# A change to a kernel

A Trainium2 kernel in raw Bass. Each change is traced through the code before it is run; then its result is given, and at the end why.

## The inputs

From the reference program:

~~~python
D_MODEL = 1024
BATCH = 1
SEQ = 256
DEPTH = 1
PLE_DIM = 256
HEAD_DIM = 64
D_MIX = D_MODEL
SB_HEADS = D_MIX // 2 // HEAD_DIM
RET_HEADS = D_MIX // 2 // HEAD_DIM
SB_WIDTH = SB_HEADS * HEAD_DIM
RET_WIDTH = RET_HEADS * HEAD_DIM
D_IN = 3 * SB_WIDTH + 4 * RET_WIDTH
Q_BLOCK = 128
RET_CHUNK = 128
ROPE_BASE = 10000.0
N_EXPERTS = 32
TOP_K = 4
D_EXPERT = D_MODEL
SWIGLU_LIMIT = 7.0
SWIGLU_ALPHA = 1.702
MOE_BLOCK = 128
EPS = 1e-6
GRID_W = 64
N_Q_HEADS = 8
N_KV_HEADS = 2
Q_PER_KV = N_Q_HEADS // N_KV_HEADS
ATTN_WIDTH = N_Q_HEADS * HEAD_DIM
KV_WIDTH = N_KV_HEADS * HEAD_DIM
ROPE_THETA = 10000.0
AXIAL_DIM = HEAD_DIM // 2
SSD_D_INNER = D_MODEL
SSD_HEADDIM = 64
SSD_HEADS = SSD_D_INNER // SSD_HEADDIM
SSD_GROUPS = 2
SSD_HEADS_PER_GROUP = SSD_HEADS // SSD_GROUPS
SSD_STATE = 128
CONV_K = 5
CHUNK = 128
CONV_CH = SSD_D_INNER + 2 * SSD_GROUPS * SSD_STATE
N_BRANCH = 2
D_FF = ((8 * D_MODEL // 3 + 255) // 256) * 256
D_IN_PROJ = sum(IN_SPLITS)
def setup_inputs(seed=0):
    out = dict(first_inputs(seed))
    for name, value in second_inputs(seed + 1).items():
        if name != "x":
            out[name + "_2"] = value
    return out
def setup_inputs(seed=0):
    import zlib
    import numpy as np
    out = dict(_drawn_inputs(seed))
    spreads = {}
    factors = {'sb_q_gain': 2.984,
     'b_up_gate': 4.549,
     'b_down': 5.169,
     'g_ple_norm': 8.0,
     'q_norm_2': 8.0,
     'k_norm_2': 8.0,
     'conv_b_2': 2.752}
    for name, (base, spread) in spreads.items():
        noise = np.random.default_rng([zlib.crc32(name.encode()), seed]).standard_normal(out[name].shape)
        drawn = base * np.exp(spread * noise) if base else spread * noise
        out[name] = __import__('jax').numpy.asarray(drawn.astype(out[name].dtype))
    for name, factor in factors.items():
        out[name] = (out[name] * factor).astype(out[name].dtype)
    return out
~~~

## The kernel

This version passes the check below. Parts that the changes do not touch are left out, as marked.

~~~python
from contextlib import ExitStack
import numpy as np
import concourse.bass as bass
from concourse import mybir
F32 = mybir.dt.float32
F32R = mybir.dt.float32r
I32 = mybir.dt.int32
U32 = mybir.dt.uint32
ALU = mybir.AluOpType
ACT = mybir.ActivationFunctionType
AX = mybir.AxisListType
P = 128
T = 256
NTB = T // P
D = 1024
KC = D // P
HD = 64
NH = 8
NSEG = 7
SEG_ORDER = (0, 1, 3, 2, 4, 5, 6)
E = 32
# ... lines 22 to 24 left out
GROUP = 4
NGROUP = E // GROUP
PAD = E + 2 * GROUP
# ... lines 28 to 34 left out
EXPERT_SLOT = (1, 2, 3, 4, 5, 0, 6, 7, 8, 9, 10, 11)
PER_EXPERT = 12
CONVK = 5
CC = 12
SSDH = 16
C_ID = 0
C_EPS = P
C_EARLY = P + 2
C_LE, C_GE, C_LT, C_GT, C_ONE = (C_EARLY + i * P for i in range(5))
C_SBM = C_EARLY + 5 * P
C_DM = C_SBM + 3 * P
# ... lines 46 to 55 stand in the diff
NVEC = V_CB + CC
B_SBQ, B_SBK, B_RQ, B_RK, B_Q2, B_K2 = (i * HD for i in range(6))
B_GG = 6 * HD
B_GB = B_GG + 512
B_RT = B_GB + 512
# ... lines 61 to 67 stand in the diff
PI2_C = float(2 * np.pi - PI2_A - np.float64(np.float32(2 * np.pi - PI2_A)))
ROUND = 12582912.0
PI_IN = 3.1415925
def constants():
    c = np.zeros((P, NCONST), np.float32)
# ... lines 73 to 84 left out
    for h in range(NH):
        at = C_DM + h * 2 * P
        diff = (col - row).astype(np.float64)
        c[:, at:at + P] = np.where(diff >= 0, np.exp(log_g[h] * np.maximum(diff, 0)), 0) * HD ** -0.5
        c[:, at + P:at + 2 * P] = np.exp(log_g[h] * (diff + P)) * HD ** -0.5
    for p in range(PASSES):
        c[:, C_SLOT + p * P:C_SLOT + (p + 1) * P] = CAP * p + col % CAP
    c[:, C_EXP:C_EXP + E] = np.arange(E)
# ... lines 93 to 103 stand in the diff
def build_program(nc, a, out):
    w_in, w_out, w_up, w_down_e = a["w_in"][0], a["w_out"][0], a["w_up_gate"][0], a["w_down"][0]
    w_in2 = a["w_in_2"][0]
    pieces, number = [], {}
    def piece(name, src, chunks, width):
        number[name] = len(pieces)
        pieces.append((src.rearrange("(k p) n -> p k n", p=P), chunks, width))
    def column_groups(tag, w, col0, groups):
        for g in range(groups):
            for half in range(2):
                piece((tag, g, half), w[half * 512:(half + 1) * 512, col0 + g * 512:col0 + (g + 1) * 512], 4, 512)
    for g in SEG_ORDER:
        for half in range(2):
            piece(("in", g, half), w_in[half * 512:(half + 1) * 512, g * 512:(g + 1) * 512], 4, 512)
    for half in range(2):
        for g in range(2):
            piece(("out", g, half), w_out[half * 512:(half + 1) * 512, g * 512:(g + 1) * 512], 4, 512)
    piece("router", a["w_router"][0], KC, E)
    before_experts = len(pieces)
    ROUNDS = E + (PASSES - 1) * E
    base_c = before_experts + PER_EXPERT * ROUNDS
# ... lines 125 to 135 stand in the diff
        piece(("attn_proj", g), a["w_attn_proj_2"][0][:, g * 512:(g + 1) * 512], 4, 512)
    column_groups("ssd_proj", a["w_ssd_proj_2"][0], 0, 2)
    column_groups("out2", a["w_out_2"][0], 0, 2)
    w_gu = a["w_gate_up_2"][0]
# ... lines 140 to 144 left out
    place = {k: n if n < late else n - late + base_c for k, n in number.items()}
# ... lines 146 to 150 left out
        before = sum(1 for k in keys if raw_slot(k) == s and number[k] <= number[key])
# ... lines 152 to 154 left out
    with ExitStack() as ctx:
        def sb(name, cols, dt=F32, parts=P):
            return ctx.enter_context(nc.sbuf_tensor(name, [parts, cols], dt))
        sems = {}
        def sem(name):
            return sems[name]
        names = ("consts consts_late vecs gains x_in0 x_in1 late_in post2_in w_used dve_step act_step vecT_ps vecT "
# ... lines 162 to 168 left out
                 "qk2 qk2T_ps qk2T s_ps s_max p_exp pT2_ps pT2 o_ps att attT_ps attT gate2 "
                 "xs_ps xs cb_ps cb z_sb segments e_ps e_exp w_ssd y_ssd across y_mul mixed mixT_ps mixT_high mixT post1_in "
                 "post_sd x4 silu_f ffn_act out_stored done").split()
        for n in names:
# ... lines 173 to 179 stand in the diff
        rope = sb("rope", 128)
        stat = sb("stat", 128)
        slot_of = sb("slot_of", 2 * PAD)
        gate_of = sb("gate_of", 2 * PAD)
        pos_i = sb("pos_i", 2, I32)
        top_i = sb("top_i", 16, U32)
# ... lines 186 to 191 stand in the diff
        ident = cc(C_ID)
        def area(at, n, parts=P):
            return arena[0:parts, at:at + n]
        def t3(ap, b):
            return ap.rearrange("p (b n) -> p b n", b=b)
        def banks(b, n):
            return PS[:, b:b + n, :].rearrange("p b n -> p (b n)")
        def parts_at(name, byte, cols):
            return nc.alloc_sbuf_tensor_at(name, [P, cols], F32R, offset=byte)[:, :]
        def pair(name, at_high, at_low, cols):
            return (parts_at(name + "_h", arena_byte + 4 * at_high, cols), parts_at(name + "_l", arena_byte + 4 * at_low, cols))
        X = area(0, 2048)
        XN = area(2048, 2048)
        XNT = pair("XNT", 4096, 6144, 2048)
# ... lines 206 to 212 left out
        TMP = area(2048, 1024)
# ... lines 214 to 231 left out
        LGT = area(20544, 256, E)
        flag_f = area(20800, 100, 1)
        PIN = area(20992, 512)
        PT = pair("PT", 21504, 22016, 512)
# ... lines 236 to 245 stand in the diff
        AEX = area(17968 + 64 * 5, 32)
        PE_ = area(2048, 1024)
        PTS = area(3072, 1024)
        ATT = area(14384, 1024)
# ... lines 250 to 256 stand in the diff
        UNIT = [area(8192 + 1024 * j, 1024) for j in range(3)]
        XDT = [area(13360 + 512 * j, 512) for j in range(2)]
        XOFF = [area(6144 + 512 * j, 512) for j in range(4)]
# ... lines 260 to 270 left out
        def size(key):
            _, chunks, width = pieces[number[key]]
            return chunks * width
        def split_view(key):
            _, chunks, width = pieces[number[key]]
# ... lines 276 to 278 left out
            def link(ins):
                n[0] += 1
                ins.then_inc(sem(name), 1)
                eng.wait_ge(sem(name), n[0])
            return link, n
        def bcast(ap, mid):
            return ap.unsqueeze(1).to_broadcast([ap.shape[0], mid, ap.shape[1]])
        def spread_last(ap, n):
# ... lines 287 to 293 stand in the diff
        GAINS = [(B_SBQ, "sb_q_gain"), (B_SBK, "sb_k_gain"), (B_RQ, "ret_q_gain"), (B_RK, "ret_k_gain"),
# ... lines 295 to 300 stand in the diff
            def load(key):
                n = number[key]
                if n >= RAW:
                    sp.wait_ge(sem("w_low"), n - RAW + 1)
                fetch(key)
            def fetch(key):
                src, chunks, width = pieces[number[key]]
                s = raw_slot(key)
                sp.dma_start(slot(s)[:, 0:chunks * width].rearrange("p (k n) -> p k n", k=chunks), src).then_inc(landed[s], 16)
            for tb in range(NTB):
                sp.dma_start(X[:, tb * D:(tb + 1) * D], a["x"][0, tb * P:(tb + 1) * P, :]).then_inc(sem(("x_in0", "x_in1")[tb]), 16)
            for key in keys[:3]:
                load(key)
            sp.dma_start(pos_i[:, :], a["positions"].rearrange("o (b p) -> p (o b)", p=P),
                         allow_slow_non_contiguous=True).then_inc(sem("gains"), 16)
# ... lines 316 to 324 stand in the diff
                dst = slot(EXPERT_SLOT[j])
                if j < KC:
                    src = w_up[e, j * P:(j + 1) * P, :]
                else:
                    dst = dst.rearrange("p (k n) -> p k n", k=2)
                    src = w_down_e[e, (j - KC) * 256:(j - KC + 1) * 256, :].rearrange("(k p) n -> p k n", p=P)
                sp.dma_start(dst, src).then_inc(landed[EXPERT_SLOT[j]], 16)
            def expert_loads(e, turn):
                for j in range(PER_EXPERT):
                    sp.wait_ge(sem("w_used"), turn * PER_EXPERT + (before_experts - PER_EXPERT + j + 1))
                    expert_load(e, j)
            for j, s in enumerate(EXPERT_SLOT):
                if s < RAW:
                    sp.wait_ge(sem("w_low"), max(n for n in range(late) if n % RAW == s) + 1)
                else:
                    sp.wait_ge(sem("w_used"), before_experts)
# ... lines 341 to 343 left out
            sp.wait_ge(sem("flags"), 1)
            any_more = sp.value_load(flag_i[0:1, 96:97])
            with sp.If(any_more > 0):
                with sp.Fori(0, PASSES - 1) as p:
                    with sp.Fori(0, E) as e:
                        more = sp.value_load(flag_i[0:1, bass.ds(p * E + e, 1)])
                        with sp.If(more > 0):
                            expert_loads(e, p * E + e + E)
                            sp.wait_ge(sem("w_used"), (p * E + e) * PER_EXPERT + (before_experts + PER_EXPERT * (E + 1)))
                            sp.sem_inc(sem("pass_end"), 1)
                        with sp.Else():
                            sp.wait_ge(sem("w_used"), (p * E + e) * PER_EXPERT + (before_experts + PER_EXPERT * E))
# ... lines 356 to 360 left out
                    sp.wait_ge(sem("w_used"), before_experts + PER_EXPERT * (ROUNDS - 1) + j + 1)
# ... lines 362 to 364 left out
                    sp.wait_ge(sem("w_used"), before_experts + PER_EXPERT * (E - 1) + j + 1)
# ... lines 366 to 376 left out
        def _(pe):
# ... lines 378 to 407 left out
            def half_group(tag, g, half, lhs, bank_of, first=0, last=7, first_rows=False):
                key = (tag, g, half) if half is not None else (tag, g)
                arrived(key)
                w = split_view(key)
                h = half or 0
                for tb in range(NTB):
                    for k in range(4):
                        c = h * 4 + k
                        if tb == 0:
                            need_chunk(c)
                        ins = product(PS[:, bank_of(tb), :], [x[:, c * 256 + tb * P:c * 256 + (tb + 1) * P] for x in lhs],
                                      [x[:, k, :] for x in w], start=c == first, stop=c == last)
                    if tb == 0 and first_rows:
                        ins.then_inc(sem("first_rows"), 1)
                ins.then_inc(sem("w_used"), 1)
# ... lines 423 to 431 left out
                ins.then_inc(sem("w_used"), 1)
            def narrow_rows(key, bank):
                arrived(key)
                w = split_view(key)
                for k in range(KC):
                    need_chunk(k)
                    ins = product(PS[0:E, bank, 0:256], [x[:, k, :] for x in w],
                                  [x[:, k * 256:(k + 1) * 256] for x in XNT], start=k == 0, stop=k == KC - 1)
                ins.then_inc(sem("w_used"), 1)
            def narrow_transposes(src, bank, signal):
                for tb in range(NTB):
                    ins = nc.tensor.transpose(PS[:, bank, 256 + tb * E:256 + (tb + 1) * E], src[:, tb * P:(tb + 1) * P], cst[0:E, C_ID:C_ID + E])
                ins.then_inc(sem(signal), 1)
            def token_rows(key, bank, width):
                arrived(key)
                w = split_view(key)
                for tb in range(NTB):
                    for k in range(KC):
                        ins = product(PS[:, bank, tb * width:(tb + 1) * width],
                                      [x[:, k * 256 + tb * P:k * 256 + (tb + 1) * P] for x in XNT],
                                      [x[:, k, :] for x in w], start=k == 0, stop=k == KC - 1)
                ins.then_inc(sem("w_used"), 1)
            pe.wait_ge(sem("consts"), 16)
# ... lines 455 to 459 left out
            def seg(g, half):
                at = SEG_ORDER.index(g)
# ... lines 462 to 502 left out
            pe.wait_ge(sem("consts_late"), 16)
# ... lines 504 to 563 left out
            pe.wait_ge(sem("gates"), 1)
# ... lines 565 to 596 left out
                ins.then_inc(sem("w_used"), 1)
# ... lines 598 to 612 left out
                    ins.then_inc(sem("w_used"), 1)
# ... lines 614 to 627 left out
            pe.wait_ge(sem("late_in"), 96)
# ... lines 629 to 681 left out
                            pe.sem_inc(sem("w_used"), PER_EXPERT)
# ... lines 683 to 689 left out
                pe.sem_inc(sem("w_used"), PER_EXPERT * (PASSES - 1) * E)
# ... lines 691 to 710 left out
                                      [x[:, k, n * 512:(n + 1) * 512] for x in w], start=k == 0, stop=k == 1)
                if tb == 0:
                    ins.then_inc(sem("first_rows"), 1)
# ... lines 714 to 756 stand in the diff
                for i in range(4):
                    h = h0 + i
                    r = 64 * (h % 2)
                    ins = nc.tensor.matmul(PS[:, i % 2, (i // 2) * 256:(i // 2) * 256 + 256],
# ... lines 761 to 792 stand in the diff
                for tb in range(NTB):
                    ins = nc.tensor.transpose(PS[:, 2 * tb + c // 4, (c % 4) * P:(c % 4 + 1) * P],
                                              XBT[:, c, tb * P:(tb + 1) * P], ident)
# ... lines 796 to 798 left out
            pe.wait_ge(sem("gate2"), 4)
# ... lines 800 to 804 left out
            def exponents(v):
# ... lines 806 to 809 left out
                nc.tensor.matmul(PS[:, 4 + v % 2, :], cc(C_LT), UNIT[v % 3][:, 512:1024], start=False, stop=True).then_inc(sem("e_ps"), 1)
# ... lines 811 to 832 left out
            for v in range(len(UNITS)):
                if v in FILL:
                    g, half = divmod(FILL.index(v), 2)
# ... lines 836 to 877 left out
                ins.then_inc(sem("w_used"), 1)
        @block.scalar
        def _(act):
            link, _n = chain(act, "act_step")
            eps = cc(C_EPS, 1)
            act.dma_start(cst[:, 0:C_EARLY], a["consts"][:, 0:C_EARLY]).then_inc(sem("consts"), 16)
# ... lines 884 to 894 left out
            def split_to(n):
                while done_splits[0] <= min(n, len(keys) - 1):
                    m = done_splits[0]
                    if m >= BUF:
                        act.wait_ge(sem("w_used"), place[keys[m - BUF]] + 1)
                    split(m)
                    done_splits[0] += 1
# ... lines 902 to 925 left out
            def head_sd(i, n):
                act.wait_ge(sem("head_sq"), i)
                nc.scalar.activation(stat[:, 32:32 + n], stat[:, 8:8 + n], ACT.Sqrt, scale=1.0 / HD, bias=eps).then_inc(sem("head_sd"), 1)
# ... lines 929 to 931 left out
                act.wait_ge(sem("w_used"), place[("in", g, 1)] + 1)
                nc.scalar.activation(PR[g], banks(2 * (at % 2), 2), ACT.Silu if g == NSEG - 1 else ACT.Copy).then_inc(sem("proj_sb"), 1)
            act.wait_ge(sem("consts"), 16)
# ... lines 935 to 978 left out
            for h in range(2):
                for part in range(2):
                    at = 64 * h + 32 * part
                    act.dma_start(BUR[at:at + E, :].rearrange("e (k n) -> e k n", k=2), up_rows[h]).then_inc(sem("late_in"), 16)
# ... lines 983 to 988 left out
            act.wait_ge(sem("late_in"), 96)
            nc.scalar.activation(BUP, BUR, ACT.Copy).then_inc(sem("bias_high"), 1)
            act.wait_ge(sem("w_used"), place["router"] + 1)
# ... lines 992 to 1010 left out
            with act.If(any_more > 0):
                with act.Fori(0, PASSES - 1) as p:
                    with act.Fori(0, E) as e:
                        more = act.value_load(flag_i[0:1, bass.ds(p * E + e, 1)])
                        with act.If(more > 0):
                            t = p * E + e
                            act.wait_ge(sem("ov_gathered"), t * 2 + 2)
                            nc.scalar.activation(SPT, PS[:, 7, 0:256], ACT.Copy).then_inc(sem("sT_slots"), 1)
# ... lines 1019 to 1021 left out
                            nc.scalar.activation(HTS, PS[:, 6, :], ACT.Copy).then_inc(sem("ov_hT"), 1)
# ... lines 1023 to 1030 left out
                act.wait_ge(sem("w_used"), before_experts + PER_EXPERT * ROUNDS)
# ... lines 1032 to 1035 left out
                    act.wait_ge(sem("w_used"), before_experts + PER_EXPERT * (E - 1) + EXPERT_SLOT.index(RAW + m % BUF) + 1)
# ... lines 1037 to 1043 left out
            nc.scalar.activation(PT[0], PS[:, 6, :], ACT.Copy).then_inc(sem("pT_high"), 1)
            split_to(number[("ple_gate", 1, 1)] + 3)
            act.wait_ge(sem("w_used"), place[("ple_gate", 1, 1)] + 1)
            nc.scalar.activation(SG, banks(0, 4), ACT.Sigmoid).then_inc(sem("ple_gate"), 1)
# ... lines 1048 to 1065 stand in the diff
                nc.scalar.activation(UB[:, 2 * c:2 * c + 2, 2:258], PS[:, XBC_BANK[c], :].rearrange("p (c n) -> p c n", c=2),
                                     ACT.Copy).then_inc(sem("xbc_sb"), 1)
                if c == 0:
                    act.wait_ge(sem("dt_abs"), 1)
                    link(nc.scalar.activation(DTA, DT, ACT.Abs))
# ... lines 1071 to 1083 stand in the diff
                    at = 60 + 4 * u + 2 * (i % 2) + i // 2
# ... lines 1085 to 1098 stand in the diff
            nc.scalar.activation(ATTT[0], banks(4, 2), ACT.Copy).then_inc(sem("attT_high"), 1)
            act.wait_ge(sem("cum_done"), 1)
            nc.scalar.activation(CUM, CUM, ACT.Exp).then_inc(sem("cum_done"), 1)
            nc.scalar.activation(CUMX, CUMX, ACT.Exp).then_inc(sem("cum_done"), 1)
            z4 = t3(Z, 2)
            for v in range(len(UNITS)):
                act.wait_ge(sem("e_ps"), v + 1)
                nc.scalar.activation(UNIT[v % 3][:, 0:512], PS[:, 4 + v % 2, :], ACT.Exp).then_inc(sem("e_exp"), 1)
                if v - 1 in (FILL[1], FILL[3]):
                    g = FILL.index(v - 1) // 2
                    act.wait_ge(sem("w_used"), place[("z", g, 1)] + 1)
                    nc.scalar.activation(z4[:, :, g * 512:(g + 1) * 512], PS[:, 6:8, :], ACT.Silu).then_inc(sem("z_sb"), 1)
# ... lines 1111 to 1114 left out
            act.dma_start(N1P, a["norm1_post_2"].to_broadcast([P, D])).then_inc(sem("post1_in"), 16)
# ... lines 1116 to 1118 left out
            for b in range(4):
                act.wait_ge(sem("mixT_ps"), b + 1)
                nc.scalar.activation(XNT[0][:, b * 512:(b + 1) * 512], PS[:, b, :], ACT.Copy).then_inc(sem("mixT_high"), 1)
            act.dma_start(N2P, a["norm2_post_2"].to_broadcast([P, D])).then_inc(sem("post2_in"), 16)
# ... lines 1123 to 1129 left out
                        act.wait_ge(sem("w_used"), place[key] + 1)
# ... lines 1131 to 1140 left out
                act.wait_ge(sem("w_used"), place[("gate", j)] + 1)
# ... lines 1142 to 1147 left out
        def _(dve):
            link, count = chain(dve, "dve_step")
            V = nc.vector
            tt, ts, stt = V.tensor_tensor, V.tensor_scalar, V.scalar_tensor_tensor
# ... lines 1152 to 1166 left out
            n_head = [0]
            def head_squares(src, n, tmp):
                link(tt(tmp, src, src, ALU.mult))
                n_head[0] += 1
                V.reduce_sum(stat[:, 8:8 + n], tmp.rearrange("p (h d) -> p h d", d=HD), AX.X).then_inc(sem("head_sq"), 1)
            def head_scale(src, n, gains):
                dve.wait_ge(sem("head_sd"), n_head[0])
                link(V.reciprocal(stat[:, 8:8 + n], stat[:, 32:32 + n]))
                s3 = src.rearrange("p (h d) -> p h d", d=HD)
                link(tt(s3, s3, spread_last(stat[:, 8:8 + n], HD), ALU.mult))
                for s, g in gains:
                    ins = tt(s, s, g, ALU.mult)
                return ins
            def rotate(x0, x1, cos, sin, tmp):
                t = tmp
                link(tt(t[0], x0, cos, ALU.mult))
                link(tt(t[1], x1, sin, ALU.mult))
                link(tt(t[2], x1, cos, ALU.mult))
                link(tt(t[3], x0, sin, ALU.mult))
                link(tt(x0, t[0], t[1], ALU.subtract))
                return tt(x1, t[2], t[3], ALU.add)
            dve.wait_ge(sem("consts"), 16)
            norm(0)
            dve.wait_ge(sem("vecT_ps"), 1)
# ... lines 1191 to 1197 stand in the diff
                link(ts(TMP[:, tb * 32:(tb + 1) * 32], cc(C_FRQ, 32), stat[:, 100 + tb:101 + tb], None, ALU.mult))
            ang, turns = TMP[:, 0:64], TMP[:, 64:128]
            link(ts(turns, ang, TWO_PI_INV, ROUND, ALU.mult, ALU.add))
            link(ts(turns, turns, ROUND, None, ALU.subtract))
            for part in (PI2_A, PI2_B, PI2_C):
                link(stt(ang, turns, -part, ang, ALU.mult, ALU.add))
            ts(ang, ang, PI_IN, -PI_IN, ALU.min, ALU.max).then_inc(sem("trig_r"), 1)
            dve.wait_ge(sem("trig"), 2)
            cos, sin = rope[:, 0:64], rope[:, 64:128]
            link(tt(cos, cos, cos, ALU.mult))
            link(ts(cos, cos, -2.0, 1.0, ALU.mult, ALU.add))
            def gain3(at, n):
                return bcast(bc[:, at:at + HD], n)
            def heads(ap):
                return ap.rearrange("p (h d) -> p h d", d=HD)
            def qkT_evac(i, bank):
                dve.wait_ge(sem("qkT_ps"), i + 1)
                V.tensor_copy(QKT[i], banks(bank, 2)).then_inc(sem("qkT"), 1)
# ... lines 1216 to 1282 left out
            V.reduce_sum(stat[:, 8:24], heads(TMP), AX.X).then_inc(sem("head_sq"), 1)
            dve.wait_ge(sem("head_sd"), n_head[0])
# ... lines 1285 to 1339 left out
            tt(g3[:, :, 0:E], t3(EXM, 2), spread_last(stat[:, 8:10], E), ALU.mult).then_inc(sem("gates"), 1)
# ... lines 1341 to 1349 left out
            dve.wait_ge(sem("gates"), 1)
            def column(of, e, tb):
                at = bass.ds(e + tb * PAD, 1) if not isinstance(e, int) else slice(e + tb * PAD, e + tb * PAD + 1)
# ... lines 1353 to 1357 left out
            def group_one_hots(e0):
                for tb in range(NTB):
                    at = bass.ds(e0 + tb * PAD, GROUP) if not isinstance(e0, int) else slice(e0 + tb * PAD, e0 + tb * PAD + GROUP)
# ... lines 1361 to 1363 left out
            def select(e):
                at = bass.ds(e + C_WHICH, 1) if not isinstance(e, int) else slice(C_WHICH + e, C_WHICH + e + 1)
# ... lines 1366 to 1387 left out
                    dve.wait_ge(sem("w_used"), e * PER_EXPERT + (before_experts + KC))
# ... lines 1389 to 1396 left out
                    dve.wait_ge(sem("w_used"), e * PER_EXPERT + (before_experts + PER_EXPERT))
# ... lines 1398 to 1418 left out
                            dve.wait_ge(sem("w_used"), t * PER_EXPERT + (before_experts + KC + PER_EXPERT * E))
# ... lines 1420 to 1426 left out
                            dve.wait_ge(sem("w_used"), t * PER_EXPERT + (before_experts + PER_EXPERT * (E + 1)))
# ... lines 1428 to 1449 left out
            for tb, (name, n) in enumerate((("first_rows", 2), ("w_used", place["ple_proj"] + 1))):
# ... lines 1451 to 1453 left out
                tt(x, x, sg, ALU.add).then_inc(sem("x3"), 1)
# ... lines 1455 to 1459 left out
            def conv(pair):
                dve.wait_ge(sem("xbc_sb"), pair + 1)
                last = {}
                for k in range(CONVK):
                    for c in (2 * pair, 2 * pair + 1):
                        w = vecT[:, V_CW + k * CC + c:V_CW + k * CC + c + 1]
                        if k == 0:
                            ins = ts(XBT[:, c, :], UB[:, c, 0:256], w, vecT[:, V_CB + c:V_CB + c + 1], ALU.mult, ALU.add)
                        else:
                            dve.wait_ge(sem("dve_step"), last[c])
                            ins = stt(XBT[:, c, :], UB[:, c, k:k + 256], w, XBT[:, c, :], ALU.mult, ALU.add)
                        if k < CONVK - 1:
                            ins.then_inc(sem("dve_step"), 1)
                            count[0] += 1
# ... lines 1474 to 1525 stand in the diff
            tt(heads(ATT), PS[:, 4:6, :].rearrange("p b (h d) -> p (b h) d", d=HD), spread_last(stat[:, 80:96], HD), ALU.mult).then_inc(sem("att"), 1)
            dve.wait_ge(sem("attT_high"), 1)
            low(ATTT[1], banks(4, 2), ATTT[0]).then_inc(sem("attT"), 1)
            dt, adt, xs = t3(DT, 2), t3(ADT, 2), t3(XS, 2)
# ... lines 1530 to 1546 left out
            def weights(v):
# ... lines 1548 to 1552 left out
                tt(w[:, 0], w[:, 0], bcast(cbm[:, P:256], 4), ALU.mult).then_inc(sem("w_ssd"), 1)
            def across_x():
                dve.wait_ge(sem("cum_done"), 3)
# ... lines 1556 to 1604 left out
                dve.wait_ge(sem("w_used"), place[("attn_proj", g)] + 1)
# ... lines 1606 to 1618 left out
            def post_norm(i, gain, signal):
                for tb in range(NTB):
                    dve.wait_ge(sem("post_sd"), 2 * i + tb + 1)
                    link(V.reciprocal(stat[:, 6 + tb:7 + tb], stat[:, 2 + tb:3 + tb]))
                    half = XN[:, tb * D:(tb + 1) * D]
# ... lines 1624 to 1632 left out
                dve.wait_ge(sem("w_used"), place[("up", j)] + 1)
# ... lines 1634 to 1641 left out
        def _(pool):
            for m, key in enumerate(keys):
                if m == late:
                    pool.wait_ge(sem("w_used"), before_experts + PER_EXPERT * ROUNDS)
                pool.wait_ge(sem("w_high"), m + 1)
                quarter = size(key) // 4
                for part in range(4):
                    at = slice(part * quarter, (part + 1) * quarter)
# ... lines 1650 to 1658 left out
def kernel(**inputs):
# ... lines 1660 to 1663 left out
    for name in _INS:
        arr = np.ascontiguousarray(inputs[name])
        arrays[f"in_{name}"] = arr
        aps[name] = nc.dram_tensor(f"in_{name}", arr.shape, mybir.dt.from_np(arr.dtype), kind="ExternalInput").ap()
    arrays["consts"] = constants()
    aps["consts"] = nc.dram_tensor("consts", (P, NCONST), F32, kind="ExternalInput").ap()
# ... lines 1670 to 1673 left out
~~~

## The check

Each version is built for the chip and then run in the instruction-level simulator with its race detector on. The run must end, and the outputs must be finite and agree with the reference within bounds. A version can fail by a data race, a semaphore race, a deadlock, NaN or inf, wrong values, a read of memory that it has not written, or a refusal by the build. The simulator fills memory that was never written with NaN and refuses most reads of bytes that still belong to an earlier tile.

## Change 1, to the kernel above

~~~diff
--- before.py
+++ after.py
@@ -46,10 +46,10 @@
 C_SLOT = C_DM + NH * 2 * P
 C_EXP = C_SLOT + PASSES * P
 C_FRQ = C_EXP + E
-C_COS = C_FRQ + HD // 2
-C_SIN = C_COS + 2 * 32
-C_WHICH = C_SIN + 2 * 32
-NCONST = C_WHICH + E + 2
+C_WHICH = C_FRQ + HD // 2
+NCST = C_WHICH + E + 2
+C_ROT = NCST
+NCONST = C_ROT + 2 * T
 V_MIX, V_FFN, V_PLE, V_SSD, V_N1, V_N2 = (i * KC for i in range(6))
 V_CW = 6 * KC
 V_CB = V_CW + CONVK * CC
@@ -61,7 +61,9 @@
 B_DTB = B_RT + E
 B_ALOG = B_DTB + 2 * SSDH
 B_DSK = B_ALOG + 2 * SSDH
-NBC = B_DSK + SSDH
+B_Q2S = B_DSK + SSDH
+B_K2S = B_Q2S + HD
+NBC = B_K2S + HD
 TWO_PI_INV = float(1.0 / (2 * np.pi))
 PI2_A = 6.28125
 PI2_B = float(np.float32(2 * np.pi - PI2_A))
@@ -93,11 +95,11 @@
     half = HD // 2
     c[:, C_FRQ:C_FRQ + half] = np.float32(10000.0) ** (-np.arange(half, dtype=np.float32) / half)
     inv = np.float32(10000.0) ** (-np.arange(0, half, 2, dtype=np.float32) / np.float32(half))
-    for tb in range(NTB):
-        t = tb * P + i
-        ang = np.concatenate([(t // 64)[:, None].astype(np.float32) * inv, (t % 64)[:, None].astype(np.float32) * inv], 1)
-        c[:, C_COS + tb * 32:C_COS + (tb + 1) * 32] = np.cos(ang)
-        c[:, C_SIN + tb * 32:C_SIN + (tb + 1) * 32] = np.sin(ang)
+    t, d = np.arange(T), i % HD
+    place = np.where((d // half == 0)[:, None], (t // 64)[None, :], (t % 64)[None, :]).astype(np.float32)
+    ang = place * inv[d % (half // 2)][:, None]
+    c[:, C_ROT:C_ROT + T] = np.cos(ang)
+    c[:, C_ROT + T:C_ROT + 2 * T] = np.sin(ang) * np.where(d % half < half // 2, -1, 1)[:, None]
     c[:, C_WHICH:C_WHICH + E] = row % E == col[:, 0:E]
     c[:, C_EPS:C_EARLY] = EPS
     return c
@@ -125,11 +127,11 @@
     late = len(pieces)
     column_groups("ple_gate", a["w_ple_gate"][0], 0, 2)
     piece("ple_proj", a["w_ple_proj"][0], 2, D)
-    column_groups("q", w_in2, 0, 1)
-    piece("kv", w_in2[:, 512:768], KC, 256)
     piece("dt", w_in2[:, 3328:3360], KC, 32)
     for c in range(6):
         piece(("xbc", c), w_in2[:, 1792 + 256 * c:2048 + 256 * c], KC, 256)
+    column_groups("q", w_in2, 0, 1)
+    piece("kv", w_in2[:, 512:768], KC, 256)
     column_groups("gates", w_in2, 3360, 4)
     column_groups("z", w_in2, 768, 2)
     for g in range(2):
@@ -173,7 +175,7 @@
             sems[n] = ctx.enter_context(nc.semaphore(n))
         landed = [ctx.enter_context(nc.semaphore(f"landed{s}")) for s in range(RING)]
         ring = sb("ring", RING * SLOT)
-        cst = sb("cst", NCONST)
+        cst = sb("cst", NCST)
         bc = sb("bc", NBC)
         arena = sb("arena", 22 * 1024)
         vecT = sb("vecT", NVEC)
@@ -186,6 +188,7 @@
         top_v = sb("top_v", 16)
         PS = ctx.enter_context(nc.psum_tensor("PS", [P, 8, 512], F32))
         arena_byte, ring_byte = nc.lookup_mloc(arena).addr, nc.lookup_mloc(ring).addr
+        gains2 = stat[:, 28:32]
         def cc(at, n=P, parts=P):
             return cst[0:parts, at:at + n]
         flag_i = nc.alloc_sbuf_tensor_at("flag_i", [1, 100], I32, offset=arena_byte + 4 * 13184)
@@ -236,10 +239,14 @@
         SG = area(8192, 2048)
         UB = area(8192, CC * 260).rearrange("p (c n) -> p c n", c=CC)
         XBT = area(11312, CC * 256).rearrange("p (c n) -> p c n", c=CC)
-        QK = area(14384, 1280)
+        QN = area(14384, 1024)
         VV = area(15664, 256)
         KD = area(15920, 512)
-        ROT2 = [area(16432 + 160 * j, 160) for j in range(4)]
+        QSW = area(2048, 1024)
+        KSW = area(3072, 512)
+        ROTT = area(3584, 512)
+        SQ2 = area(16432, 1280)
+        ROTQ, ROTK = area(14384, 1024), area(15920, 512)
         QT = area(16432, 1024)
         KT = area(17456, 512)
         DT, ADT, CUM, CUMX, DTA = (area(17968 + 64 * j, 64) for j in range(5))
@@ -250,7 +257,6 @@
         ATTT = pair("ATTT", 2048, 3072, 1024)
         GATES = area(18432, 4096)
         DTT = area(18432, 256, 2 * SSDH)
-        SQ2 = area(2048, 1280)
         Z = area(14384, 2048)
         CBM = area(16432, 1536)
         XS = area(11312, 2048)
@@ -287,7 +293,7 @@
             return ap.unsqueeze(2).to_broadcast([ap.shape[0], ap.shape[1], n])
         def FFN_BANK(j):
             return 2 * ((j + 2) % 4)
-        XBC_BANK = (2, 3, 4, 5, 0, 1)
+        XBC_BANK = (2, 3, 4, 5, 6, 7)
         UNITS = [(q, c) for q in range(4) for c in range(2)]
         FILL = (0, 1, 2, 3)
         NORM_BANK = (4, 4, 4, 4, 0, 0)
@@ -295,6 +301,7 @@
                  (B_Q2, "q_norm_2"), (B_K2, "k_norm_2"), (B_GG, "ret_gn_gain"), (B_GB, "ret_gn_bias"),
                  (B_RT, "b_router"), (B_DTB, "dt_bias_f_2"), (B_DTB + SSDH, "dt_bias_b_2"),
                  (B_ALOG, "a_log_f_2"), (B_ALOG + SSDH, "a_log_b_2"), (B_DSK, "d_skip_2")]
+        SWAPPED = [(B_Q2S, "q_norm_2"), (B_K2S, "k_norm_2")]
         block = ctx.enter_context(nc.Block())
         @block.sync
         def _(sp):
@@ -316,9 +323,14 @@
             for at, name in GAINS:
                 n = a[name].shape[1]
                 sp.dma_start(bc[:, at:at + n], a[name].to_broadcast([P, n])).then_inc(sem("gains"), 16)
+            for at, name in SWAPPED:
+                dst = bc[:, at:at + HD].rearrange("p (i b j) -> p i b j", i=2, b=2)
+                src = a[name].to_broadcast([P, HD]).rearrange("p (i b j) -> p i b j", i=2, b=2)
+                for b in range(2):
+                    sp.dma_start(dst[:, :, b, :], src[:, :, 1 - b, :]).then_inc(sem("gains"), 16)
             for key in keys[3:RAW]:
                 load(key)
-            sp.dma_start(cst[:, C_EARLY:], a["consts"][:, C_EARLY:]).then_inc(sem("consts_late"), 16)
+            sp.dma_start(cst[:, C_EARLY:], a["consts"][:, C_EARLY:NCST]).then_inc(sem("consts_late"), 16)
             for key in keys[RAW:late]:
                 load(key)
             def expert_load(e, j):
@@ -714,43 +726,36 @@
             ins.then_inc(sem("w_used"), 1)
             norm_T(3)
             takes("xnT", 12)
-            for half in range(2):
-                half_group("q", 0, half, XNT, lambda tb: tb)
-            token_rows("kv", 7, 256)
-            narrow_rows("dt", 6)
+            for j, at in enumerate((B_Q2, B_Q2S, B_K2, B_K2S)):
+                for odd in range(2):
+                    nc.tensor.matmul(PS[64 * odd:64 * odd + 64, 1, j:j + 1], bc[:, at:at + HD], cc(C_ID, 1), start=True, stop=True)
+            narrow_rows("dt", 0)
             for c in range(6):
-                if c == 4:
-                    pe.wait_ge(sem("q_sb"), 1)
                 feature_rows(("xbc", c), XBC_BANK[c])
                 if c == 0:
                     pe.wait_ge(sem("dtT"), 1)
-                    narrow_transposes(DTT, 6, "dt_ps")
+                    narrow_transposes(DTT, 0, "dt_ps")
+            adt = t3(ADT, 2)
+            pe.wait_ge(sem("adt"), 1)
+            pe.wait_ge(sem("xbc_sb"), 1)
+            for tb in range(NTB):
+                nc.tensor.matmul(PS[:, 2, tb * 32:tb * 32 + 16], cc(C_LE), adt[:, tb, 0:16], start=True, stop=True)
+                nc.tensor.matmul(PS[:, 2, tb * 32 + 16:tb * 32 + 32], cc(C_GE), adt[:, tb, 16:32], start=True, stop=True)
+                ins = nc.tensor.matmul(PS[:, 2, 64 + tb * 32:96 + tb * 32], cc(C_ONE), adt[:, tb, :], start=True, stop=True)
+            ins.then_inc(sem("cum_ps"), 1)
+            for half in range(2):
+                half_group("q", 0, half, XNT, lambda tb: tb)
+            pe.wait_ge(sem("xbc_sb"), 2)
+            token_rows("kv", 3, 256)
             def gates(i):
                 g, half = divmod(i, 2)
                 if half == 0:
                     if g == 0:
-                        pe.wait_ge(sem("kv_sb"), 1)
-                        pe.wait_ge(sem("qk2T"), 1)
+                        pe.wait_ge(sem("xbc_sb"), 6)
                     else:
                         pe.wait_ge(sem("gate2"), g)
                 half_group("gates", g, half, XNT, lambda tb: 6 + tb)
-            pe.wait_ge(sem("dt_abs"), 1)
-            pe.wait_ge(sem("kv_sb"), 1)
-            pe.wait_ge(sem("qk2"), 2)
-            for c in range(4):
-                for tb in range(NTB):
-                    ins = nc.tensor.transpose(PS[:, 6 + c // 2, (c % 2) * 256 + tb * P:(c % 2) * 256 + (tb + 1) * P],
-                                              t3(QK, 2)[:, tb, c * P:(c + 1) * P], ident)
-            ins.then_inc(sem("qk2T_ps"), 1)
-            pe.wait_ge(sem("xbc_sb"), 6)
-            for kv in range(2):
-                for tb in range(NTB):
-                    ins = nc.tensor.transpose(PS[:, 2, kv * 256 + tb * P:kv * 256 + (tb + 1) * P],
-                                              t3(KD, 2)[:, tb, kv * P:(kv + 1) * P], ident)
-            ins.then_inc(sem("qk2T_ps"), 1)
-            pe.wait_ge(sem("qk2T"), 2)
-            adt = t3(ADT, 2)
-            for u in range(4):
+            def scores(u):
                 tb, h0 = u // 2, 4 * (u % 2)
                 if u >= 1:
                     pe.wait_ge(sem("p_exp"), 4 * u)
@@ -761,32 +766,46 @@
                                            t3(QT, 4)[r:r + 64, h // 2, tb * P:(tb + 1) * P],
                                            t3(KT, 2)[r:r + 64, h // 4, :], start=True, stop=True)
                 ins.then_inc(sem("s_ps"), 1)
-                gates(2 * u)
+            def p_transposes(u):
                 pe.wait_ge(sem("p_exp"), 4 * (u + 1))
-                if u >= 1:
-                    pe.wait_ge(sem("pT2"), u)
                 for i in range(4):
                     for kb in range(2):
                         ins = nc.tensor.transpose(PS[:, 2 + i // 2, (i % 2) * 256 + kb * P:(i % 2) * 256 + (kb + 1) * P],
                                                   t3(PE_, 4)[:, i, kb * P:(kb + 1) * P], ident)
                 ins.then_inc(sem("pT2_ps"), 1)
-                gates(2 * u + 1)
+            def attend(u):
+                tb, h0 = u // 2, 4 * (u % 2)
                 pe.wait_ge(sem("pT2"), u + 1)
-                if u == 2:
-                    pe.wait_ge(sem("cum_done"), 1)
                 for i in range(4):
                     h = h0 + i
                     for kb in range(2):
                         ins = nc.tensor.matmul(PS[:, 4 + tb, h * HD:(h + 1) * HD], t3(PTS, 4)[:, i, kb * P:(kb + 1) * P],
                                                t3(VV, 2)[:, kb, (h // 4) * HD:(h // 4 + 1) * HD], start=kb == 0, stop=kb == 1)
                 ins.then_inc(sem("o_ps"), 1)
-                if u == 0:
-                    pe.wait_ge(sem("adt"), 1)
+            for i in range(4):
+                gates(i)
+            pe.wait_ge(sem("qk2"), 1)
+            for src, bank in ((QN, 4), (QSW, 0)):
+                for c in range(4):
                     for tb in range(NTB):
-                        nc.tensor.matmul(PS[:, 5, tb * 32:tb * 32 + 16], cc(C_LE), adt[:, tb, 0:16], start=True, stop=True)
-                        nc.tensor.matmul(PS[:, 5, tb * 32 + 16:tb * 32 + 32], cc(C_GE), adt[:, tb, 16:32], start=True, stop=True)
-                        ins = nc.tensor.matmul(PS[:, 5, 64 + tb * 32:96 + tb * 32], cc(C_ONE), adt[:, tb, :], start=True, stop=True)
-                    ins.then_inc(sem("cum_ps"), 1)
+                        ins = nc.tensor.transpose(PS[:, bank + c // 2, (c % 2) * 256 + tb * P:(c % 2) * 256 + (tb + 1) * P],
+                                                  t3(src, 2)[:, tb, c * P:(c + 1) * P], ident)
+            ins.then_inc(sem("qk2T_ps"), 1)
+            pe.wait_ge(sem("qk2"), 2)
+            for src, bank in ((KD, 2), (KSW, 3)):
+                for kv in range(2):
+                    for tb in range(NTB):
+                        ins = nc.tensor.transpose(PS[:, bank, kv * 256 + tb * P:kv * 256 + (tb + 1) * P],
+                                                  t3(src, 2)[:, tb, kv * P:(kv + 1) * P], ident)
+            ins.then_inc(sem("qk2T_ps"), 1)
+            pe.wait_ge(sem("qk2T"), 2)
+            scores(0)
+            for u in range(4):
+                gates(4 + u)
+                p_transposes(u)
+                if u < 3:
+                    scores(u + 1)
+                attend(u)
             pe.wait_ge(sem("silu_c"), CC)
             pe.wait_ge(sem("pT2"), 4)
             for c in range(KC):
@@ -1048,18 +1067,16 @@
             split_to(number["ple_proj"] + 3)
             norm(3, "x3")
             norm_evac(3, V_N1)
-            split_to(number[("q", 0, 1)] + 3)
-            act.wait_ge(sem("w_used"), place[("q", 0, 1)] + 1)
-            nc.scalar.activation(t3(QK, 2)[:, :, 0:512], PS[:, 0:2, :], ACT.Copy).then_inc(sem("q_sb"), 1)
-            split_to(number["kv"] + 3)
-            act.wait_ge(sem("w_used"), place["kv"] + 1)
-            kv = PS[:, 7, :].rearrange("p (b n) -> p b n", b=2)
-            link(nc.scalar.activation(t3(QK, 2)[:, :, 512:640], kv[:, :, 0:P], ACT.Copy))
-            nc.scalar.activation(t3(VV, 2), kv[:, :, P:256], ACT.Copy).then_inc(sem("kv_sb"), 1)
-            head_sd(6, 20)
+            act.dma_start(ROTT, a["consts"][:, C_ROT:C_ROT + 2 * T]).then_inc(sem("late_in"), 16)
+            silus = iter(range(CC))
+            def conv_silu(n):
+                for _ in range(n):
+                    c = next(silus)
+                    act.wait_ge(sem("conv"), c + 1)
+                    nc.scalar.activation(XBT[:, c, :], XBT[:, c, :], ACT.Silu).then_inc(sem("silu_c"), 1)
             split_to(number["dt"] + 3)
             act.wait_ge(sem("w_used"), place["dt"] + 1)
-            nc.scalar.activation(DTT, PS[0:32, 6, 0:256], ACT.Copy).then_inc(sem("dtT"), 1)
+            nc.scalar.activation(DTT, PS[0:32, 0, 0:256], ACT.Copy).then_inc(sem("dtT"), 1)
             for c in range(6):
                 split_to(number[("xbc", c)] + 3)
                 act.wait_ge(sem("w_used"), place[("xbc", c)] + 1)
@@ -1071,13 +1088,27 @@
                     link(nc.scalar.activation(DTA, DTA, ACT.Exp, scale=-1.0))
                     nc.scalar.activation(DTA, DTA, ACT.Ln, bias=1.0).then_inc(sem("a_exp"), 1)
                     nc.scalar.activation(AEX, bc[:, B_ALOG:B_ALOG + 32], ACT.Exp).then_inc(sem("a_exp"), 1)
-            silus = iter(range(CC))
-            def conv_silu(n):
-                for _ in range(n):
-                    c = next(silus)
-                    act.wait_ge(sem("conv"), c + 1)
-                    nc.scalar.activation(XBT[:, c, :], XBT[:, c, :], ACT.Silu).then_inc(sem("silu_c"), 1)
+            split_to(number[("q", 0, 0)] + 3)
+            conv_silu(6)
+            split_to(number[("q", 0, 1)] + 3)
+            conv_silu(4)
+            act.wait_ge(sem("w_used"), place[("q", 0, 1)] + 1)
+            nc.scalar.activation(t3(SQ2[:, 0:1024], 2), PS[:, 0:2, :], ACT.Square).then_inc(sem("q_sb"), 1)
+            split_to(number["kv"] + 3)
+            act.wait_ge(sem("w_used"), place["kv"] + 1)
+            kv = PS[:, 3, :].rearrange("p (b n) -> p b n", b=2)
+            link(nc.scalar.activation(t3(SQ2[:, 1024:1280], 2), kv[:, :, 0:P], ACT.Square))
+            nc.scalar.activation(t3(VV, 2), kv[:, :, P:256], ACT.Copy).then_inc(sem("kv_sb"), 1)
+            conv_silu(2)
+            head_sd(6, 20)
             gates4 = GATES.rearrange("p (b n) -> p b n", b=2)
+            def gate_out(u):
+                act.wait_ge(sem("w_used"), place[("gates", u, 1)] + 1)
+                nc.scalar.activation(gates4[:, :, u * 512:(u + 1) * 512], PS[:, 6:8, :], ACT.Sigmoid).then_inc(sem("gate2"), 1)
+            for u in range(2):
+                split_to(number[("gates", u, 0)] + 3)
+                gate_out(u)
+                split_to(number[("gates", u, 1)] + 3)
             for u in range(4):
                 act.wait_ge(sem("s_max"), u + 1)
                 for i in range(4):
@@ -1085,14 +1116,11 @@
                     nc.scalar.activation(t3(PE_, 4)[:, i, :], PS[:, i % 2, (i // 2) * 256:(i // 2) * 256 + 256], ACT.Exp,
                                          scale=HD ** -0.5, bias=stat[:, at:at + 1],
                                          accum_out=stat[:, 80 + 4 * u + i:81 + 4 * u + i]).then_inc(sem("p_exp"), 1)
-                split_to(number[("gates", u, 0)] + 3)
                 act.wait_ge(sem("pT2_ps"), u + 1)
                 nc.scalar.activation(PTS, banks(2, 2), ACT.Copy).then_inc(sem("pT2"), 1)
-                if u in (1, 2):
-                    conv_silu(CC // 2)
-                split_to(number[("gates", u, 1)] + 3)
-                act.wait_ge(sem("w_used"), place[("gates", u, 1)] + 1)
-                nc.scalar.activation(gates4[:, :, u * 512:(u + 1) * 512], PS[:, 6:8, :], ACT.Sigmoid).then_inc(sem("gate2"), 1)
+                if u in (1, 3):
+                    gate_out(2 + u // 2)
+                split_to(number[("gates", 2 + u // 2, u % 2)] + 3)
             act.wait_ge(sem("xs_ps"), 1)
             nc.scalar.activation(XS, banks(0, 4), ACT.Copy).then_inc(sem("xs"), 1)
             act.wait_ge(sem("attT_ps"), 1)
@@ -1191,7 +1219,7 @@
             V.tensor_copy(vecT[:, :], PS[:, 0, 0:NVEC]).then_inc(sem("vecT"), 1)
             dve.wait_ge(sem("vecT"), 1)
             norm_evac(0, V_MIX)
-            dve.wait_ge(sem("gains"), (1 + len(GAINS)) * 16)
+            dve.wait_ge(sem("gains"), (1 + len(GAINS) + 2 * len(SWAPPED)) * 16)
             dve.wait_ge(sem("consts_late"), 16)
             link(V.tensor_copy(stat[:, 100:102], pos_i[:, :]))
             for tb in range(NTB):
@@ -1474,52 +1502,58 @@
                             last[c] = count[0]
                         else:
                             ins.then_inc(sem("conv"), 1)
-            dve.wait_ge(sem("kv_sb"), 1)
-            dve.wait_ge(sem("q_sb"), 1)
-            qk4 = QK.rearrange("p (b h d) -> p b h d", b=2, d=HD)
-            parts = []
-            for tb in range(NTB):
-                parts += [(qk4[:, tb, 0:8, :], gain3(B_Q2, 8)), (qk4[:, tb, 8:10, :], gain3(B_K2, 2))]
-            head_squares(QK, 20, SQ2)
-            link(head_scale(QK, 20, parts))
             dve.wait_ge(sem("dt_ps"), 1)
-            tt(t3(DT, 2), PS[:, 6, 256:320].rearrange("p (b n) -> p b n", b=2), bcast(bc[:, B_DTB:B_DTB + 32], 2), ALU.add).then_inc(sem("dt_abs"), 1)
-            for tb in range(NTB):
-                for i in range(2):
-                    x = qk4[:, tb, :, 32 * i:32 * i + 32]
-                    at = tb * 32 + 16 * i
-                    link(rotate(x[:, :, 0:16], x[:, :, 16:32], bcast(cc(C_COS + at, 16), 10), bcast(cc(C_SIN + at, 16), 10),
-                                [r[:, 0:160].rearrange("p (h d) -> p h d", h=10) for r in ROT2]))
-            kd = KD.rearrange("p (b h c d) -> p b h c d", b=2, h=2, c=2)
-            for tb in range(NTB):
-                for c in range(2):
-                    ins = V.tensor_copy(kd[:, tb, :, c, :], qk4[:, tb, 8:10, :])
-                    if (tb, c) != (1, 1):
-                        link(ins)
-            ins.then_inc(sem("qk2"), 2)
-            for pair in range(3):
-                conv(pair)
+            tt(t3(DT, 2), PS[:, 0, 256:320].rearrange("p (b n) -> p b n", b=2), bcast(bc[:, B_DTB:B_DTB + 32], 2), ALU.add).then_inc(sem("dt_abs"), 1)
+            V.tensor_copy(gains2, PS[:, 1, 0:4])
+            conv(0)
             dve.wait_ge(sem("dt_abs"), 1)
             dve.wait_ge(sem("a_exp"), 2)
             stt(DT, DT, 0.0, DTA, ALU.max, ALU.add).then_inc(sem("dt_sp"), 1)
             dve.wait_ge(sem("dt_sp"), 1)
             stt(t3(ADT, 2), t3(DT, 2), -1.0, bcast(AEX, 2), ALU.mult, ALU.mult).then_inc(sem("adt"), 1)
-            conv(3)
+            for c in range(1, 6):
+                conv(c)
+            dve.wait_ge(sem("adt"), 1)
+            dve.wait_ge(sem("cum_ps"), 1)
+            link(V.tensor_copy(CUM, PS[:, 2, 0:64]))
+            tt(CUMX, PS[:, 2, 64:128], CUM, ALU.subtract).then_inc(sem("cum_done"), 1)
+            dve.wait_ge(sem("q_sb"), 1)
+            V.reduce_sum(stat[:, 8:24], heads(SQ2[:, 0:1024]), AX.X)
+            dve.wait_ge(sem("kv_sb"), 1)
+            n_head[0] += 1
+            V.reduce_sum(stat[:, 24:28], heads(SQ2[:, 1024:1280]), AX.X).then_inc(sem("head_sq"), 1)
+            dve.wait_ge(sem("head_sd"), n_head[0])
+            link(V.reciprocal(stat[:, 8:28], stat[:, 32:52]))
+            q = PS[:, 0:2, :].rearrange("p b (h d) -> p (b h) d", d=HD)
+            tt(heads(QN), q, spread_last(stat[:, 8:24], HD), ALU.mult)
+            def swapped(out, x, scale, n):
+                o, x = (y.rearrange("p h (i b j) -> p h i b j", i=2, b=2) for y in (out, x))
+                s = scale.unsqueeze(2).unsqueeze(3).to_broadcast([P, n, 2, 16])
+                for b in range(2):
+                    ins = tt(o[:, :, :, b, :], x[:, :, :, 1 - b, :], s, ALU.mult)
+                return ins
+            swapped(heads(QSW), q, stat[:, 8:24], 16).then_inc(sem("qk2"), 1)
+            for tb in range(NTB):
+                k = PS[:, 3, tb * 256:tb * 256 + P].rearrange("p (h d) -> p h d", d=HD)
+                s = stat[:, 24 + 2 * tb:26 + 2 * tb]
+                for c in range(2):
+                    kd, ks = (x[:, tb * 256:(tb + 1) * 256].rearrange("p (h c d) -> p h c d", h=2, c=2)[:, :, c, :] for x in (KD, KSW))
+                    tt(kd, k, spread_last(s, HD), ALU.mult)
+                    ins = swapped(ks, k, s, 2)
+            ins.then_inc(sem("qk2"), 1)
+            dve.wait_ge(sem("late_in"), 112)
+            def rotated(out, tmp, banks_of, n, at):
+                link(stt(t3(tmp, n), t3(banks_of[1], n), gains2[:, at + 1:at + 2], bcast(ROTT[:, T:2 * T], n), ALU.mult, ALU.mult))
+                link(stt(t3(out, n), t3(banks_of[0], n), gains2[:, at:at + 1], bcast(ROTT[:, 0:T], n), ALU.mult, ALU.mult))
+                tt(out, out, tmp, ALU.add).then_inc(sem("qk2T"), 1)
             dve.wait_ge(sem("qk2T_ps"), 1)
-            V.tensor_copy(QT, banks(6, 2)).then_inc(sem("qk2T"), 1)
+            rotated(QT, ROTQ, (banks(4, 2), banks(0, 2)), 4, 0)
             dve.wait_ge(sem("qk2T_ps"), 2)
-            V.tensor_copy(KT, PS[:, 2, :]).then_inc(sem("qk2T"), 1)
+            rotated(KT, ROTK, (PS[:, 2, :], PS[:, 3, :]), 2, 2)
             for u in range(4):
                 dve.wait_ge(sem("s_ps"), u + 1)
                 link(V.reduce_max(stat[:, 102:106], PS[:, 0:2, :].rearrange("p b (i n) -> p (b i) n", i=2), AX.X))
                 ts(stat[:, 60 + 4 * u:64 + 4 * u], stat[:, 102:106], -(HD ** -0.5), None, ALU.mult).then_inc(sem("s_max"), 1)
-                if u < 2:
-                    conv(4 + u)
-                if u == 1:
-                    dve.wait_ge(sem("adt"), 1)
-                    dve.wait_ge(sem("cum_ps"), 1)
-                    link(V.tensor_copy(CUM, PS[:, 5, 0:64]))
-                    tt(CUMX, PS[:, 5, 64:128], CUM, ALU.subtract).then_inc(sem("cum_done"), 1)
             dve.wait_ge(sem("p_exp"), 16)
             link(V.reciprocal(stat[:, 80:96], stat[:, 80:96]))
             dve.wait_ge(sem("o_ps"), 4)
~~~

### Trace

1. The hunks in order.
 - Constants: `C_COS`/`C_SIN` go, `NCST` ends the SBUF table, and `C_ROT` (512 columns) stays in DRAM only.
 - `bc` gains `B_Q2S`, `B_K2S`.
 - `constants()` builds a transposed cos/signed-sin table.
 - Pieces are reordered: dt, xbc, q, kv, gates.
 - `gains2 = stat[:, 28:32]`. New areas: `QN`, `QSW` 2048, `KSW` 3072, `ROTT` 3584, `SQ2` 16432, with `ROTQ`/`ROTK` aliasing `QN`/`KD`.
 - `XBC_BANK` becomes 2..7.
 - SP: four swapped gain DMAs; `consts_late` ends at `NCST`.
 - PE: gain matmuls in bank 1, dt in bank 0, cum in bank 2, kv in bank 3, then gates and attention in a new order.
 - ACT: `ROTT` DMA, Square from PSUM, silu moved, `gate_out`.
 - DVE: `gains` count, normalisation from PSUM, `swapped`, `rotated`.

2. Table and space. `cst` loses 128 columns and `bc` gains 128, so the SBUF total is unchanged. In `constants()`, d = i % 64; d//32 picks t//64 or t%64, and `inv[d % 16]` has 16 entries. The old code gave row place to the first 32 dims and column place to the rest, so they agree. Sine is negated for d % 32 < 16, which matches x0·cos − x1·sin for the low half and x1·cos + x0·sin for the high half.

3. Gains. Each SWAPPED entry issues two DMAs, and the wait is `(1 + len(GAINS) + 2 * len(SWAPPED)) * 16`: four added, four counted. Block b takes source block 1-b, so both halves of all 64 columns are written. Other waits on `gains`, if any, are in left-out lines.

4. Gain matmuls. K=128, M=64, N=1: column 0 of the identity picks `bc[0, at+m]` into partitions 64*odd+m. Output starts 0 and 64 are legal column tiles. Do they complete before `V.tensor_copy(gains2, PS[:, 1, 0:4])`? They carry no increment, but DVE waits `dt_ps`, raised by a later transpose on PE, and the Trainium skill's TensorE page states matmuls complete in program order. Stat 28:32 lies between sums 8:28 and deviations 32:52, so nothing printed after it overwrites it before use.

5. dt and xbc. Bank 0 takes dt rows; ACT copies `PS[0:32, 0, 0:256]` to `DTT`; PE waits `dtT` before the transposes; DVE reads 256:320 after `dt_ps`. Meanwhile PE writes banks 3..7 for the remaining xbc, which are disjoint. Banks 6 and 7 formerly took dt and kv at this point, so they are free, and `narrow_rows` has already needed every XNT chunk.

6. cum and q. PE waits `adt` and `xbc_sb` 1, then writes cum into bank 2, whose xbc0 ACT has copied. Can q overwrite bank 0 or 1 under a DVE read? `adt` comes after the DT add and the gains copy on DVE's FIFO; closed. kv goes to bank 3 after `xbc_sb` 2, which covers xbc1.

7. ACT/PE/DVE cycle check. After c=0 ACT waits `dt_abs`; that needs `dt_ps`, and PE gets there after xbc0 with `dtT` already given. DVE `conv(0)` needs only `xbc_sb` 1. ACT's `conv_silu(6)` needs conv(0..2), whose evacuations precede it. q needs `adt`, already producible. `conv_silu(4)` needs conv(4), with `xbc_sb` 6 already reached. `conv_silu(2)` needs conv(5), before any DVE wait on q. Then DVE takes `cum_ps`, `q_sb`, `kv_sb` and raises `head_sq`; `n_head` still rises once, so 6 holds.

8. Splits. The value of BUF is left out; with lookahead 3 and the piece order, each `split_to(x+3)` at BUF 4 asks for piece x-1. At dt: ple_proj. At `("q",0,1)`: q half 0, which PE reaches with `adt`. At `("gates",0,0)`: kv. At loop u=0, `("gates",2,0)` asks for gates(1,1), consumed by PE's `gates(3)`. At u=3, it asks for gates(3,0), consumed before. No cycle.

9. Gate semaphores. `gates(0)` waits `xbc_sb` 6, freeing banks 6 and 7. `gates(2)` waits `gate2` 1, from `gate_out(0)` needing only `gates(1)`. `gates(4)` waits 2, and `gate_out(1)` precedes ACT's exponential loop. `gates(6)` waits 3, from `gate_out(2)` at ACT u=1, which needs gates(5), issued before p_transposes(1). Total is 4, as the later wait expects.

10. Normalisation. Square writes 16432..17712, below DT at 17968. Sums sit at 8+8*tb+h for q and 24+2*tb+h for k, the indices read later. The reciprocal is linked. `swapped` operands have free dims h, i, j, three, matching the Vector page's three-dimensional tensor_tensor layout; one input is PSUM, the scale SBUF. `QN` and `QSW` precede `qk2` 1 on FIFO order; the K writes precede `qk2` 2.

11. Transposes. Q goes to banks 4, 5 and 0, 1: xbc2/3 were copied, and DVE finished the q reads with `qk2` 1. K goes to 2 and 3: CUM was copied earlier, kv read by `qk2` 2. DVE meanwhile reads 4, 5, 0, 1; banks are disjoint.

12. `rotated`. Is `ROTT` safe in XN's tail (3584..4096)? ACT issues it after `norm_evac(3)`, which reads transposes of XN from PSUM; that body is left out, but it cannot evacuate before the transposes. The wait `late_in` 112 is 96 plus 16, and ACT passed 96 before issuing, so no earlier wait is ambiguous. ROTQ overwrites `QN` after `qk2T_ps` 1, ROTK overwrites `KD` after 2. Each stt has one PSUM tensor and links precede the add. QT reuses `SQ2` after its DVE sums.

13. Attention. `PE_` (2048) and `PTS` (3072) overwrite QSW, KSW and ROTT only after `s_max`, later than both rotations. p_transposes(u) lost its `pT2` wait; attend(u-1) waited `pT2` u just before, which covers banks 2 and 3. PTS is rewritten after p_transposes(u+1), behind attend(u). VV's removed `kv_sb` wait is covered by ACT order before `pT2`. Bank 5 no longer carries cum, so the dropped `cum_done` wait guards nothing.

14. Forecast: no printed line leaves an unguarded access, cycle or wrong index. The riskiest new access is `ROTT` in XN, closed by `norm_evac(3)` before the DMA and `late_in` 112 before the read. The check should be passed.

Verdict before the run: it passes the check (chance of passing: 80 in 100).

### Result

The version passed the check.

## Why change 1 passed

A near version failed with a data race:

~~~text
PsumBankConflict: PSUM bank conflict (core 0): Activation READ(PS) and the earlier PE WRITE(PS) both use PSUM bank 0, partitions 0-31, and nothing orders them: the earlier instruction is PE instruction #3037 and engine Activation is only synchronized with PE instructions through #3030.
Prior Instruction I-2521 :  PE Matmult out=[dt.float32@PS_set+387:[[4096, 64], [1, 1]]] in=[dt.float32@cst_set:[[3812, 128], [1, 1]], dt.float32@bc_set+1584:[[1648, 128], [1, 64]]] start_tensor_calc=True stop_tensor_calc=True tile_size=(128, 64) tile_position=(0, 0) 
[cut]
~~~

From that version to this one:

~~~diff
--- before.py
+++ after.py
@@ -727,8 +727,8 @@
             norm_T(3)
             takes("xnT", 12)
-            narrow_rows("dt", 0)
             for j, at in enumerate((B_Q2, B_Q2S, B_K2, B_K2S)):
                 for odd in range(2):
-                    nc.tensor.matmul(PS[64 * odd:64 * odd + 64, 0, 384 + j:385 + j], bc[:, at:at + HD], cc(C_ID, 1), start=True, stop=True)
+                    nc.tensor.matmul(PS[64 * odd:64 * odd + 64, 1, j:j + 1], bc[:, at:at + HD], cc(C_ID, 1), start=True, stop=True)
+            narrow_rows("dt", 0)
             for c in range(6):
                 feature_rows(("xbc", c), XBC_BANK[c])
@@ -1505,5 +1505,5 @@
             dve.wait_ge(sem("dt_ps"), 1)
             tt(t3(DT, 2), PS[:, 0, 256:320].rearrange("p (b n) -> p b n", b=2), bcast(bc[:, B_DTB:B_DTB + 32], 2), ALU.add).then_inc(sem("dt_abs"), 1)
-            V.tensor_copy(gains2, PS[:, 0, 384:388])
+            V.tensor_copy(gains2, PS[:, 1, 0:4])
             conv(0)
             dve.wait_ge(sem("dt_abs"), 1)
~~~

The place that could most easily break is the eight gain matmuls, which carry no increment. In the near version they wrote `PS[64 * odd:64 * odd + 64, 0, 384 + j:385 + j]`, after `narrow_rows("dt", 0)`. That helper's `w_used` increment sits on its own last product, so ACT's `act.wait_ge(sem("w_used"), place["dt"] + 1)` does not cover the later gain matmuls. ACT then reads bank 0 with `PS[0:32, 0, 0:256]`. The message says this: Activation READ against PE #3037, a Matmult reading `bc_set` and `cst_set`, synchronized only through #3030. The columns differ, but the bank and partitions 0-31 are shared; the PSUM skill page's rule is that two engines conflict per bank and 32-partition quadrant, not per address.

In this version the gain matmuls write `PS[..., 1, j:j + 1]` and stand before `narrow_rows("dt", 0)`. Bank 1 is not read by ACT there, and the dt increment now comes later in PE order than all eight. The DVE read `V.tensor_copy(gains2, PS[:, 1, 0:4])` follows `dt_ps`, raised by still later PE transposes. Either half of the edit alone would likely close this pair (not run).

On a chip. No chip run of this version is shown, and a pass in the simulator leaves that open.

The trace in hindsight. The forecast was right. Step 4 closed the gain matmuls' DVE read through `dt_ps`, and step 5 named bank 0's ACT copy; neither set the gain matmuls against that copy, the pair that failed in the near version. Step 7 is incomplete in its order of DVE waits but harmless. Step 8 assumed BUF 4, which is left out; step 3 left other `gains` waits, and step 12 the body of `norm_evac(3)`, to left-out lines. The pass settles for the simulator the doubts about `ROTT` in XN's tail, the gate and split order, and the operand shapes of `swapped`.

To carry over. When matmuls without an increment are added near a PSUM read by another engine, check that, directly or through another engine's wait, the reader waits for a PE matmul or transpose issued after them (or for an explicit PE drain) or PE waits for the reader before them, or that they use another bank or quadrant; disjoint columns in the same bank and quadrant do not help.
